# A change to a kernel

A Trainium2 kernel in Tile. Each change is traced through the code before it is run; then its result is given, and at the end why.

## The inputs

From the reference program:

~~~python
D_MODEL = 1024
BATCH = 1
SEQ = 512
DEPTH = 2
N_MIXERS = 2
N_A = (DEPTH + 1) // 2
N_B = DEPTH // 2
D_RNN = D_MODEL
LRU_BLOCKS = 16
LRU_BW = D_RNN // LRU_BLOCKS
LRU_CONV = 4
LRU_C = 8.0
RWKV_N = 64
RWKV_H = D_MODEL // RWKV_N
R_DECAY = 64
R_AAA = 64
R_GATE = 160
GN_EPS = 64e-5
D_FF = 3 * D_MODEL
FFN_CONV = 3
RMS_EPS = 1e-6
kernel_name = 'hybrid_rglru_rwkv7_convffn'
_drawn_inputs = setup_inputs
def setup_inputs(seed: int = 0) -> dict:
    key = jax.random.key(seed)
    ks = iter(jax.random.split(key, 48))
    f32 = jnp.float32
    nrm = lambda shape, scale: jax.random.normal(next(ks), shape, f32) * scale
    uni = lambda shape, lo, hi: jax.random.uniform(next(ks), shape, f32, lo, hi)
    d = D_MODEL
    u_a = uni((N_A, D_RNN), 0.9, 0.999)
    a_init = u_a ** (1.0 / LRU_C)
    return {
        'x': nrm((BATCH, SEQ, d), 1.0),
        'lru_norm': 1.0 + nrm((N_A, d), 0.02),
        'lru_w_in': nrm((N_A, d, 2 * D_RNN), d ** -0.5),
        'lru_b_in': nrm((N_A, 2 * D_RNN), 0.01),
        'lru_conv_w': nrm((N_A, LRU_CONV, D_RNN), LRU_CONV ** -0.5),
        'lru_conv_b': nrm((N_A, D_RNN), 0.01),
        'lru_gate_w': nrm((N_A, 2, LRU_BLOCKS, LRU_BW, LRU_BW), LRU_BW ** -0.5),
        'lru_gate_b': nrm((N_A, 2, LRU_BLOCKS, LRU_BW), 0.01),
        'lru_lambda': jnp.log(a_init) - jnp.log1p(-a_init),
        'lru_w_out': nrm((N_A, D_RNN, d), D_RNN ** -0.5),
        'lru_b_out': nrm((N_A, d), 0.01),
        'rwkv_norm': 1.0 + nrm((N_B, d), 0.02),
        'rwkv_mix': uni((N_B, 6, d), 0.0, 1.0),
        'rwkv_w_rkv': nrm((N_B, 3, d, d), d ** -0.5),
        'rwkv_w0': uni((N_B, d), -5.0, -1.0),
        'rwkv_w1': nrm((N_B, d, R_DECAY), d ** -0.5),
        'rwkv_w2': nrm((N_B, R_DECAY, d), 0.1 * R_DECAY ** -0.5),
        'rwkv_a0': nrm((N_B, d), 0.1),
        'rwkv_a1': nrm((N_B, d, R_AAA), d ** -0.5),
        'rwkv_a2': nrm((N_B, R_AAA, d), 0.1 * R_AAA ** -0.5),
        'rwkv_g1': nrm((N_B, d, R_GATE), d ** -0.5),
        'rwkv_g2': nrm((N_B, R_GATE, d), R_GATE ** -0.5),
        'rwkv_k_k': 0.85 + nrm((N_B, d), 0.05),
        'rwkv_k_a': 1.0 + nrm((N_B, d), 0.05),
        'rwkv_r_k': nrm((N_B, RWKV_H, RWKV_N), 0.1),
        'rwkv_ln_w': 1.0 + nrm((N_B, d), 0.02),
        'rwkv_ln_b': nrm((N_B, d), 0.01),
        'rwkv_w_out': nrm((N_B, d, d), d ** -0.5),
        'ffn_norm': 1.0 + nrm((DEPTH, d), 0.02),
        'ffn_w_up': nrm((DEPTH, d, 2 * D_FF), d ** -0.5),
        'ffn_conv_w': nrm((DEPTH, FFN_CONV, D_FF), FFN_CONV ** -0.5),
        'ffn_conv_b': nrm((DEPTH, D_FF), 0.01),
        'ffn_w_down': nrm((DEPTH, D_FF, d), D_FF ** -0.5),
        'final_norm': 1.0 + nrm((d,), 0.02),
    }
def setup_inputs(seed=0):
    import zlib
    import numpy as np
    out = dict(_drawn_inputs(seed))
    spreads = {}
    factors = {'lru_norm': 3.71,
     'lru_gate_b': 8.0,
     'lru_b_out': 16.467,
     'rwkv_norm': 3.418,
     'rwkv_w1': 8.0,
     'rwkv_w2': 8.0,
     'rwkv_a0': 2.97,
     'rwkv_a1': 3.14,
     'rwkv_a2': 3.123,
     'rwkv_k_k': 3.48,
     'rwkv_ln_w': 50.344,
     'rwkv_ln_b': 64.0,
     'ffn_conv_b': 28.751,
     'final_norm': 8.036,
     'ffn_norm': 8.0}
    for name, (base, spread) in spreads.items():
        noise = np.random.default_rng([zlib.crc32(name.encode()), seed]).standard_normal(out[name].shape)
        drawn = base * np.exp(spread * noise) if base else spread * noise
        out[name] = __import__('jax').numpy.asarray(drawn.astype(out[name].dtype))
    for name, factor in factors.items():
        out[name] = (out[name] * factor).astype(out[name].dtype)
    return out
~~~

## The kernel

This version passes the check below. Parts that the changes do not touch are left out, as marked.

~~~python
from contextlib import ExitStack
import concourse.bass as bass
import concourse.tile as tile
from concourse import mybir
from concourse.masks import make_identity
F32 = mybir.dt.float32
F32R = mybir.dt.float32r
AF = mybir.ActivationFunctionType
ALU = mybir.AluOpType
AX = mybir.AxisListType
PSUM = bass.MemoryType.PSUM
DRAM = bass.MemoryType.DRAM
NOSYNC = mybir.DependencyInfo(mybir.DependencyClass.NoSync, mybir.DependencyReason.DATA)
P = 128
D = 1024
T = 512
KB = D // P
DFF = 3072
FB = DFF // P
C = 64
NC = T // C
EPS = 1e-6
# ... lines 23 to 40 stand in the diff
    def mm3(self, ps, w, x, start, stop, more=False):
        wh, wl = w
        xh, xl = x
        mm = lambda *a, **kw: self.nc.tensor.matmul(ps, *a, skip_group_check=more, **kw)
        mm(wh, xh, start=start, stop=False)
        mm(wh, xl, start=False, stop=False)
        mm(wl, xh, start=False, stop=stop)
    def push(self, task, lane=0):
        self.tasks[lane].append(task)
    def background(self, n, lane=0):
        tasks = self.tasks[lane]
        self.due[lane] += n
        while self.due[lane] >= 1:
            self.due[lane] -= 1
            while tasks and next(tasks[0], None) is None:
                tasks.pop(0)
    def need(self, what):
        while what not in self.done:
            self.background(1)
    def drain(self):
        for lane, tasks in enumerate(self.tasks):
            while tasks:
                self.background(1, lane)
        self.due = [0, 0, 0]
    def bank(self, name="ps"):
        return self.psum.tile([P, 512], F32, tag="bank", name=name, bufs=8)
    def b4(self, dt, shape, name):
        return self.xsp.tile([P] + list(shape), dt, tag="b4", name=name, bufs=N4)
    def pair(self, name):
        t = self.b4(F32R, (2, T), name)
        return t[:, 0], t[:, 1]
    def split(self, src, hi, lo, dve=False, pin=False):
        put = (self.nc.vector.tensor_copy if dve else self.nc.scalar.copy)(hi, src)
        if pin:
            self.tc.keep_in_program_order(put)
        self.nc.vector.tensor_tensor(lo, src, hi.bitcast(F32), ALU.subtract)
    def plan_weights(self):
# ... lines 78 to 85 stand in the diff
            for g in groups:
# ... lines 87 to 93 stand in the diff
                    a = lambda i, j: piece(up, j * 512, (1 - i) * DFF + n * 256, 4)
                    if n in HALVES:
                        for first, more in (((0, 0), None), ((1, 1), (1, 0)), ((0, 1), None), ((1, 0), (0, 0)), ((1, 1), None)):
                            plan.append((a(*first), 4, True, more and a(*more)))
                    else:
                        for i, j in ((1, 0), (0, 0), (1, 1), (0, 1)):
                            plan.append((a(i, j), 4, False, None))
                self.quads.append(len(plan))
            def dd(row, n):
                for g in range(2):
                    for k in range(0, n, 2):
                        add(dn, row + k * P, g * 512)
            gu(0)
            for six in range(1, 6):
                gu(six)
# ... lines 109 to 125 stand in the diff
        self.n_load = self.n_split = self.n_used = 0
    def weights_load(self, upto):
        while self.n_load < min(upto, len(self.plan)):
# ... lines 129 to 135 stand in the diff
            self.n_load += 1
    def weights_split(self, upto, pin=False):
        while self.n_split < min(upto, len(self.plan)):
            i = self.n_split
            if self.plan[i][2]:
                self.n_split += 1
                continue
            self.weights_load(i + 1)
            raw = self.loaded.pop(i)
            k = self.plan[i][1]
            hi = self.b4(F32R, (k, D // k), f"wh{i}")
            lo = self.b4(F32R, (k, D // k), f"wl{i}")
            for j in range(k) if i == 0 else [slice(0, k)]:
                self.split(raw[:, j], hi[:, j], lo[:, j], pin=pin)
            self.splitted[i] = (hi, lo)
            self.n_split += 1
    def next_weights(self, ahead=2):
        while self.plan[self.n_used][2]:
            self.n_used += 1
        i = self.n_used
        self.weights_load(i + 3)
# ... lines 157 to 159 left out
    def project_gen(self, xs, evac, nob=4, kb=8, kc=2, join=2, early=None, x0=0, ahead=2):
        pss = [self.bank(f"acc{o}") for o in range(nob)]
        n = kb // kc
        for cs in [[c] for c in range(n - join)] + [list(range(max(n - join, 0), n))]:
            first = early and cs[0] == 0
            ws = [self.next_weights(1 if first else ahead) for _ in cs]
            if first:
                (wh, wl), = ws
                for o in range(nob):
                    self.mm3(pss[o], (wh[:, 0, o * P : (o + 1) * P], wl[:, 0, o * P : (o + 1) * P]), xs[0], True, False)
                early()
                self.weights_split(2, pin=True)
            for o in range(nob):
                for c, (wh, wl) in zip(cs, ws):
                    for k in range(1 if first else 0, kc):
                        kk = c * kc + k
                        self.mm3(pss[o], (wh[:, k, o * P : (o + 1) * P], wl[:, k, o * P : (o + 1) * P]),
                                 xs[x0 + kk], kk == 0, kk == kb - 1)
                        if k % 2:
# ... lines 179 to 181 left out
                            half = len(cs) == 2 and 2 * o + 2 == nob and k == kc - 1 and c == cs[-1]
                            yield c + 1 if last else c if half else 0
    def project(self, *args, after=None, rate=2, rate1=0, **kw):
        for c in self.project_gen(*args, **kw):
            self.background(rate)
            self.background(rate1, 1)
            if c and after:
                after(c - 1)
    def setup(self):
        self.tasks, self.due, self.done = ([], [], []), [0, 0, 0], set()
        nc, tc, ctx = self.nc, self.tc, self.ctx
        self.const = ctx.enter_context(tc.tile_pool(name="const", bufs=1))
        self.psum = ctx.enter_context(tc.tile_pool(name="psum", bufs=1, space=PSUM))
        self.xsp = ctx.enter_context(tc.tile_pool(name="xsp", bufs=1))
        dram = ctx.enter_context(tc.tile_pool(name="dram", bufs=1, space=DRAM))
        self.xd = dram.tile([P, KB, T], F32, name="xd")
        self.tgd = dram.tile([160, T], F32, name="tgd")
        c = self.const
        self.x = c.tile([P, KB, T], F32, tag="x", name="x", bufs=1)
        c.tile([P, 24], F32, name="pad")
        self.ident = c.tile([P, P], F32, name="ident")
        make_identity(nc, self.ident)
        self.inv_d = c.tile([P, 1], F32, name="inv_d")
        nc.vector.memset(self.inv_d, 1.0 / D)
        self.mhalf = c.tile([P, 1], F32, name="mhalf")
        nc.scalar.mul(self.mhalf, self.inv_d, -0.5 * D)
        self.pv = c.tile([P, 4 * P], F32, name="pv")
        self.col = {}
        for g, group in enumerate(PARAMS):
            r = 0
# ... lines 212 to 242 stand in the diff
        nc.vector.tensor_scalar(self.om, self.vec("rwkv_mix", 0, 48), -1.0, 1.0, ALU.mult, ALU.add)
        nc.vector.tensor_scalar(self.oka, self.vec("rwkv_k_a", 0, 8), -1.0, 1.0, ALU.mult, ALU.add)
        nc.vector.tensor_scalar(self.nkk, self.vec("rwkv_k_k", 0, 8), -1.0, None, ALU.mult)
        yield 1
    def vec(self, name, i, n=1):
        c = self.col[name] + i
# ... lines 249 to 262 stand in the diff
            nc.scalar.activation(self.sqacc, xb, AF.Square)
        else:
            sq = self.xsp.tile([P, T], F32, tag="sq", name="sq", bufs=3)
            nc.scalar.activation(sq, xb, AF.Square)
            nc.vector.tensor_tensor(self.sqacc, self.sqacc, sq, ALU.add)
    def norm_end(self, rbs):
        nc = self.nc
        ps = self.bank("ssq")
        for b in range(4):
            nc.tensor.matmul(ps[:, b : b + 1], self.sqacc[:, b * P : (b + 1) * P], self.inv_d, start=True, stop=True)
        ms = self.xsp.tile([P, 4], F32, tag="ms", name="ms", bufs=2)
        nc.vector.tensor_scalar(ms, ps[:, :4], EPS, None, ALU.add)
        yield from self.inverse_root(ms, rbs)
    def inverse_root(self, ms, rbs):
        nc = self.nc
        rs = self.rs = self.xsp.tile([P, 4], F32, tag="rs", name="rs", bufs=2)
        nc.gpsimd.tensor_tensor(rs, ms, self.mhalf.to_broadcast([P, 4]), ALU.pow)
        yield 1
        pb = self.bank("rbc")
        for b in range(4):
            nc.tensor.matmul(pb[:, b * P : (b + 1) * P], rs[:, b : b + 1].to_broadcast([P, P]), self.ident, start=True, stop=True)
        rb = self.xsp.tile([P, T], F32, tag="sq", name="rb", bufs=3)
        nc.scalar.copy(rb, pb)
        rbs.append(rb)
# ... lines 287 to 343 stand in the diff
            gl = pool.tile([P, 8, P], F32R, name="gl")
            nsp, sp, hsp, cb2, nb, gbi = (pool.tile([P, 8], F32, name=n) for n in ("nsp8", "sp8", "hsp8", "cb2", "nb", "gbi"))
            half = lambda e: slice(e * 64, e * 64 + 64)
            inorder = {}
            def behind(name, ins):
                if name in inorder:
                    tc.add_manual_dep(ins.ins, inorder[name].ins.name, NOSYNC, reason="tables")
                return ins
            def gate_weights():
                lam = self.vec("lru_lambda", 0, 8)
                y, s, s2 = (pool.tile([P, 8], F32, name=n) for n in ("spy", "sps", "sps2"))
                nc.scalar.activation(y, lam, AF.Abs)
                nc.scalar.activation(y, y, AF.Exp, scale=-1.0)
                nc.vector.tensor_scalar(s, y, 2.0, None, ALU.add)
                nc.vector.reciprocal(s, s)
                nc.vector.tensor_tensor(s, s, y, ALU.mult)
                nc.vector.tensor_tensor(s2, s, s, ALU.mult)
                nc.vector.tensor_scalar(sp, s2, 1.0 / 17, None, ALU.mult)
                yield 1
                for j in range(7, 0, -1):
                    nc.vector.scalar_tensor_tensor(sp, sp, 1.0 / (2 * j + 1), s2, ALU.add, ALU.mult)
                nc.vector.tensor_scalar(sp, sp, 1.0, None, ALU.add)
                yield 1
                nc.vector.tensor_tensor(sp, sp, s, ALU.mult)
                nc.vector.tensor_scalar(sp, sp, 16.0, None, ALU.mult)
                nc.vector.tensor_scalar(s, lam, -8.0, 0.0, ALU.mult, ALU.max)
                nc.vector.tensor_tensor(sp, sp, s, ALU.add)
                nc.vector.tensor_scalar(nsp, sp, -1.0, None, ALU.mult)
                nc.vector.tensor_scalar(hsp, sp, 0.5, None, ALU.mult)
                bu = self.vec("lru_b_in", 8, 8)
                nc.vector.tensor_tensor(cb2, self.vec("lru_conv_w", 0, 8), self.vec("lru_conv_w", 8, 8), ALU.add)
                for j in range(2, 4):
                    nc.vector.tensor_tensor(cb2, cb2, self.vec("lru_conv_w", 8 * j, 8), ALU.add)
                nc.vector.tensor_tensor(cb2, cb2, bu, ALU.mult)
                nc.vector.tensor_tensor(cb2, cb2, self.vec("lru_conv_b", 0, 8), ALU.add)
                nc.vector.tensor_scalar(nb, bu, -1.0, None, ALU.mult)
                yield 1
                for e in range(2):
# ... lines 382 to 410 stand in the diff
                nc.vector.tensor_tensor(u[:, 3:], ps, rbs[0], ALU.mult)
            def gates(b):
                u = us.pop(b)
                xr = t("xr", 3)
                cw = lambda j: self.vec("lru_conv_w", j * 8 + b)
                nc.vector.tensor_scalar(xr, u[:, 0:T], cw(0), cb2[:, b : b + 1], ALU.mult, ALU.add)
# ... lines 417 to 424 left out
                for j, (w, x) in enumerate(((gh, xh), (gh, xl), (gl, xh))):
                    for e in range(2):
                        nc.tensor.matmul(ps[e], w[half(e), b, :], x[half(e)], start=j == 0, stop=j == 2, tile_position=(e * 64, 0))
                yield 1
                r, i, th = t("r", 6), t("i", 9), t("th", 6)
                for e in range(2):
                    h, o = half(e), half(1 - e)
                    behind("exp", nc.scalar.activation(r[h], ps[e][h], AF.Sigmoid, bias=self.vec("lru_gate_b", b)[h]))
                    behind("exp", nc.scalar.activation(i[h], ps[e][o], AF.Sigmoid, bias=gbi[o, b : b + 1]))
                yield 1
                inorder["th"] = behind("exp", nc.scalar.activation(th, r, AF.Tanh, scale=hsp[:, b : b + 1]))
                nc.vector.tensor_tensor(i, i, xr, ALU.mult)
                st[b] = (r, i, th)
                yield 1
            def recur(bs):
                for b in bs:
                    inorder["sqrt"] = behind("th", nc.scalar.activation(st[b][2], st[b][2], AF.Sqrt))
                    nc.vector.tensor_tensor(st[b][1], st[b][1], st[b][2], ALU.mult)
                    yield 1
                for b in bs:
                    r, i, th = st[b]
                    last = behind("sqrt", nc.scalar.activation(r, r, AF.Exp, scale=nsp[:, b : b + 1]))
# ... lines 447 to 452 left out
            def branch(b, ps):
                yn[b] = t("yn", 4)
                nc.vector.tensor_tensor(yn[b], ps, rbs[0], ALU.mult)
            def gated(bs):
                for b in bs:
                    behind("exp", nc.scalar.activation(yn[b], yn[b], AF.Gelu_apprx_tanh, bias=self.vec("lru_b_in", b)))
                    yield 1
                for b in bs:
                    hs = st[b][1]
                    nc.vector.tensor_tensor(hs, hs, yn[b], ALU.mult)
                    if b % 2:
                        oh, ol = self.pair("out")
                    else:
                        ox = pool.tile([P, 2, T], F32R, tag="out", name="out", bufs=4)
                        oh, ol = ox[:, 0], ox[:, 1]
                    self.split(hs, oh, ol)
                    outs[b] = (oh, ol)
                    yield 1
            self.push(blocks())
            for g in range(2):
                self.project(xs, lambda o, ps: take(g * 4 + o, ps), after=None if g else first, rate=1.2, join=2 if g else 1,
                             early=None if g else lambda: block(1))
                for b in (0, 1, 2, 3) if g == 0 else (4, 5):
                    self.push(gates(b))
            self.push(recur(range(4)))
            for b in (6, 7):
                self.push(gates(b))
            self.push(recur(range(4, 8)))
            for g in range(2):
                self.project(xs, lambda o, ps: branch(g * 4 + o, ps), rate=1.9)
                self.push(gated(range(g * 4, g * 4 + 4)))
            xs2 = {}
            self.norm_begin()
            def fin(b, ps):
                xb = self.x[:, b, :]
                nc.vector.scalar_tensor_tensor(xb, ps, self.vec("lru_b_out", b), xb, ALU.add, ALU.add)
                xs2[b] = self.norm_block(b, self.vec("ffn_norm", b))
            for g in range(2):
                self.project(outs, lambda o, ps: fin(g * 4 + o, ps), rate=1.7)
        return xs2
    def ffn(self, l, xs, finish, after=None):
        nc, tc = self.nc, self.tc
        last = l == 1
        with tc.tile_pool(name=f"ffn{l}", bufs=1) as pool:
            def t(tag, bufs, dt=F32, n=T):
                return pool.tile([P, n], dt, tag=tag, name=tag, bufs=bufs)
            rbs, norm = [], []
# ... lines 500 to 504 left out
            if last:
                xtok = pool.tile([P, 4, D], F32, name="xtok")
            def by_tokens():
                for b in range(4):
                    for h in range(2):
                        ps = self.bank("xtk")
                        for j in range(4):
                            nc.tensor.transpose(ps[:, j * P : (j + 1) * P], self.x[:, h * 4 + j, b * P : (b + 1) * P], self.ident)
                        nc.scalar.copy(xtok[:, b, h * 512 : (h + 1) * 512], ps)
                        yield 1
            def start(c):
                if c == 0:
                    norm.append(self.norm_end(rbs))
                    next(norm[0])
                elif c == 1:
                    next(norm[0])
                    if last:
                        self.push(by_tokens())
# ... lines 523 to 525 left out
            gain = lambda b: self.vec("ffn_norm", l * 8 + b)
            def operands():
                n1, t2, t3, t4 = sums
                def parts(t, k, f):
                    nc.scalar.copy(t[:, 0, k], f)
                    nc.vector.tensor_tensor(t[:, 1, k], f, t[:, 0, k].bitcast(F32), ALU.subtract)
                stt = nc.vector.scalar_tensor_tensor
                minus = pool.tile([P, 4], F32, name="minus")
                nc.vector.tensor_scalar(minus, self.vec("ffn_norm", l * 8 + 4, 4), -1.0, None, ALU.mult)
                for k in range(4):
                    x1, x2 = self.x[:, k, :], self.x[:, 4 + k, :]
                    d, f = two(t("s", 7)), two(t("s", 7))
                    nc.scalar.mul(d[:, 0], x1[:, H:], gain(k))
                    stt(d[:, 1], x1[:, 0:H], gain(k), d[:, 0], ALU.mult, ALU.subtract)
                    parts(n1, k, d[:, 1])
                    stt(f[:, 0], x2[:, H:], minus[:, k : k + 1], d[:, 1], ALU.mult, ALU.subtract)
                    parts(t2, k, f[:, 0])
                    stt(f[:, 1], x2[:, 0:H], minus[:, k : k + 1], f[:, 0], ALU.mult, ALU.subtract)
                    parts(t4, k, f[:, 1])
                    stt(d[:, 1], x2[:, H:], gain(4 + k), d[:, 0], ALU.mult, ALU.subtract)
                    parts(t3, k, d[:, 1])
                op = {i: [tuple(part[:, h] for part in xs[k + k0][:2]) for k in range(4)]
# ... lines 548 to 552 left out
            def hidden(n):
                if last and n // 2 % 2:
                    if n == 2:
                        self.drain()
# ... lines 557 to 564 left out
            class Pair:
# ... lines 566 to 578 left out
                def room(pair):
                    pair.hid = hidden(pair.n)
                    hids.extend((pair.hid[:, e, 0], pair.hid[:, e, 1]) for e in range(2))
            class Whole(Pair):
                order = (("G0", "U0", "G1", "U1"), ())
                def weights(pair, p):
# ... lines 585 to 607 left out
            class Halves(Pair):
                order = ((1, 5, 6, 2, 7), (3, 4))
                def weights(pair, p):
# ... lines 611 to 677 left out
            def products(upto, more=2):
                while True:
# ... lines 680 to 683 left out
                    if p == "G0" and n + 1 in HALVES:
                        self.weights_load(quads[n + 1] + 4)
# ... lines 686 to 693 left out
            def down(n, b0, blocks, between, then):
                final = n == 11
                pieces = blocks // 2
                for g in range(2):
                    if last:
                        pss = [self.bank(f"acc{o}") for o in range(4)]
                        end = final and g == 1
                        for cs in [range(pieces)] if g else [(i,) for i in range(pieces)]:
# ... lines 702 to 704 left out
                            for b in range(4):
                                s = slice(b * P, (b + 1) * P)
                                for m in (slice(0, 256), slice(256, 512)) if end and b == 3 else (slice(0, 512),):
# ... lines 708 to 715 left out
                                    if cs[-1] == pieces - 1:
# ... lines 717 to 724 left out
                    else:
                        def ev(o, ps):
# ... lines 727 to 729 left out
                            if final:
                                finish(b, room)
                        def hook(c):
                            if not g and c == 0:
                                between()
                            elif not g and c == pieces - 1:
                                then()
                        self.project(hids, ev, kb=blocks, join=2 if g else 1, rate=0.5 if final else 2, after=hook, x0=b0)
            rooms = []
            def room(b):
                if b % 2 == 0:
                    rooms.append(pool.tile([P, 2, 2, T], F32R, tag="xt", name="hx", bufs=4))
                return rooms[-1][:, b % 2, 0], rooms[-1][:, b % 2, 1]
            for n in range(3, 12, 2):
                products((n, 7))
                if n == 11 and not last:
                    self.norm_begin()
                    self.push(self.lora_weights())
                down(n, 2 * n - 6, 4 if n < 11 else 8, lambda: products((n, 4)), lambda: ahead(at[0] + 2))
            if not last:
                after()
# ... lines 751 to 765 stand in the diff
            t = self.b4(F32, (KB, P), "lt")
            scaled(t[:, :, 0:64], wa[:, :, 0:64], v, 3, 64)
            scaled(t[:, :, 64:128], wa[:, :, 64:128], v, 4, 64)
            yield 1
            hi, lo = self.b4(F32R, (KB, P), key), self.b4(F32R, (KB, P), key)
            self.split(t, hi, lo)
# ... lines 772 to 778 stand in the diff
        s = self.b4(F32R, (KB, 2, 64), "g2")
        self.split(t, s[:, :, 0], s[:, :, 1])
        self.lora["g2"] = s
        yield 1
        for key, v in (("g0", self.om), ("g1", mix)):
            t = self.b4(F32, (KB, P), "lt")
            scaled(t, g, v, 5, P)
            yield 1
            hi, lo = self.b4(F32R, (KB, P), key), self.b4(F32R, (KB, P), key)
            self.split(t, hi, lo)
            self.lora[key] = (hi, lo)
            yield 1
    def rwkv(self):
        nc, tc = self.nc, self.tc
        x = self.x
        with tc.tile_pool(name="rbig", bufs=1) as big:
            big.tile([P, 32], F32, name="pad")
            PC = big.tile([P, KB, NC], F32, name="PC")
            selk = big.tile([P, KB, 32], F32, name="selk")
            early = [big.tile([P, 2, 2, T], F32R, tag=f"LT{i}", name=f"early{i}", bufs=1) for i in range(2)]
            again = lambda name, *shape, dt=F32: big.tile([P] + list(shape), dt, tag=name, name=name, bufs=1)
            self.LT, self.big = lambda i: again(f"LT{i}", 32, C), big
            with tc.tile_pool(name="rl", bufs=1) as pool:
# ... lines 802 to 804 left out
            with tc.tile_pool(name="rk", bufs=1) as pool:
                mv = self.rwkv_krv(pool, mk, mr, AR, BK, PC, selk, LTs)
            with tc.tile_pool(name="rch", bufs=1) as pool:
                return self.rwkv_chunks(pool, mv, AR, BK, PC, selk, LTs, again)
    def mix(self, i, cb, at=None, late=False, dve=(False, False)):
        nc, h = self.nc, self.x
        mt = self.xsp.tile([P, T], F32, tag="sq", name="mt", bufs=3)
        v = self.om[:, i * 8 + cb : i * 8 + cb + 1]
        if dve[0]:
            nc.vector.tensor_scalar(mt, h[:, cb, :], v, None, ALU.mult)
        else:
            m = nc.scalar.mul(mt, h[:, cb, :], v)
            if late:
                self.tc.keep_in_program_order(m)
        nc.vector.scalar_tensor_tensor(mt[:, 1:], h[:, cb, : T - 1], self.vec("rwkv_mix", i * 8 + cb), mt[:, 1:], ALU.mult, ALU.add)
        hi, lo = at or self.pair("mix")
        self.split(mt, hi, lo, dve[1])
        return hi, lo
    def mixes(self, i, out):
        for cb in range(len(out), KB):
            out.append(self.mix(i, cb, late=True, dve=(False, True) if i == 0 else (True, False)))
# ... lines 826 to 835 left out
    def rwkv_lora(self, xs):
        nc = self.nc
        self.drain()
        L = self.lora
        w = lambda key, cb: (L[key][0][:, cb, :], L[key][1][:, cb, :])
        ps = {}
        self.mk, rbs = [], []
        norm = self.norm_end(rbs)
        def first(*keys):
            for key in keys:
                ps[key] = self.bank("l" + key)
            for cb in range(KB):
                for key in keys:
# ... lines 849 to 860 left out
                nc.vector.scalar_tensor_tensor(self.x[:, cb, :], self.x[:, cb, :], self.vec("rwkv_norm", cb), rbs[0], ALU.mult, ALU.mult)
# ... lines 862 to 868 left out
        self.first = ps, rb
    def rwkv_lora_k(self, pool, AR, BK, early):
        nc, I = self.nc, self.I
        (ps, rb), mk = self.first, self.mk
        def shifted(cur, old, name):
            f = pool.tile([P, T], F32, tag="lf", name=name, bufs=2)
            g = pool.tile([P, T + 1], F32, tag="lo", name=name, bufs=1)
# ... lines 876 to 887 left out
        nc.vector.scalar_tensor_tensor(self.x[:, 7, :], self.x[:, 7, :], self.vec("rwkv_norm", 7), rb, ALU.mult, ALU.mult)
# ... lines 889 to 895 left out
            f3 = pool.tile([P, T + 1], F32, tag="lo", name="lf3", bufs=1)[0:32]
# ... lines 897 to 905 left out
        def second():
# ... lines 907 to 911 left out
            for name in ("w2", "a2"):
                raw = self.b4(F32, (D,), "l2raw")
# ... lines 914 to 945 left out
        self.drain()
        return mk, mr
    def rwkv_krv(self, pool, mk, mr, AR, BK, PC, selk, LTs):
# ... lines 949 to 962 left out
                nc.gpsimd.tensor_copy(selk[hb, b, e : e + 1], self.vec("rwkv_r_k", b)[hb])
# ... lines 964 to 974 left out
        def prepare(g):
            ssq = self.bank("ssq")
            sqs = []
            for j in range(4):
# ... lines 979 to 984 left out
                sq, pinv, fac, kp = two[:, j % 2], t("pinv", 2), t("fac", 1), t("kp", 1)
# ... lines 986 to 996 left out
                nc.vector.scalar_tensor_tensor(a, a, self.vec("rwkv_k_k", b), bytok(kp), ALU.mult, ALU.mult)
# ... lines 998 to 1010 left out
            pv = pt.rearrange("p (c j w) -> p c j w", c=4, w=32)[:, :, :, 0:2]
# ... lines 1012 to 1067 left out
    def solve(self, H, AR, BK, LTs):
        nc = self.nc
        half = lambda i: slice(i * 64, i * 64 + 64)
# ... lines 1071 to 1079 left out
        for c in range(0, 4, 2):
# ... lines 1081 to 1089 left out
            for h in range(2):
                pv = pvs[h]
# ... lines 1092 to 1101 left out
        X = self.b4(F32, (32, 32), "X")
# ... lines 1103 to 1123 left out
        lo = [slice(q * 64, q * 64 + 32) for q in range(2)]
        hi = [slice(q * 64 + 32, q * 64 + 64) for q in range(2)]
        bank = lambda name: self.bank(name).rearrange("p (u s) -> p u s", s=32)
        for g in range(2):
            us = slice(g * 16, g * 16 + 16)
# ... lines 1129 to 1136 left out
        for g in range(2):
            us = slice(g * 16, g * 16 + 16)
# ... lines 1139 to 1146 left out
    def rwkv_chunks(self, pool, mv, AR, BK, PC, selk, LTs, again):
        nc, tc, I = self.nc, self.tc, self.I
        V = self.x.rearrange("p k t -> p (k t)").rearrange("p (c n) -> p c n", c=4)
        half = lambda i: slice(i * 64, i * 64 + 64)
# ... lines 1151 to 1176 left out
        def groups(n):
# ... lines 1178 to 1227 left out
        def step(n, between):
# ... lines 1229 to 1235 left out
            flat = lambda t: t.rearrange("p i h t -> p i (h t)")
# ... lines 1237 to 1291 left out
        def tail(H, c2):
            y = ytok[H, c2].rearrange("p b (h i) -> p (b h) i", h=2)
            wide = lambda ap: ap.unsqueeze(2).to_broadcast([P, 8, C])
            sm = lambda name: self.xsp.tile([P, 8, C], F32, tag="sq", name=name, bufs=3)
# ... lines 1296 to 1299 left out
            sq = sm("ysq")
# ... lines 1301 to 1338 left out
            bt = self.xsp.tile([P, T], F32, tag="sq", name="bt", bufs=3)
# ... lines 1340 to 1347 left out
        def gate_weights():
            tg, tg2, w, w2 = (self.b4(F32, (n,), "g2raw") for n in (T, T, D, D))
            nc.sync.dma_start(tg, self.tgd[0:P, :])
            nc.sync.dma_start(w, I["rwkv_g2"][0, 0:P])
            for e in range(3):
                r = slice(e * 32, e * 32 + 32)
                nc.sync.dma_start(tg2[r], self.tgd[P:160, :])
                nc.sync.dma_start(w2[r], I["rwkv_g2"][0, P:160])
            for _ in range(6):
                yield 1
            tgs = self.pair("tgs")
            self.split(tg, *tgs)
            yield 1
            ts, ws = self.b4(F32R, (T,), "tgs2")[0:96], self.b4(F32R, (D,), "g2s")[0:96]
            for t, raw, r in ((ts, tg2, slice(32, 64)), (ws, w2, slice(64, 96))):
                nc.scalar.copy(t, raw[0:96])
                nc.vector.tensor_tensor(t[r], raw[r], t[r].bitcast(F32), ALU.subtract)
            yield 1
            wp = self.b4(F32R, (D,), "g2h"), self.b4(F32R, (D,), "g2l")
            self.split(w, *wp)
            g2.extend([tgs, ts, wp, ws])
            yield 1
# ... lines 1370 to 1377 left out
            yb = self.xsp.tile([P, T], F32, tag="sq", name="yg", bufs=3)
# ... lines 1379 to 1383 left out
        def first_half():
# ... lines 1385 to 1388 left out
            xs = [ys[b] for b in range(4)]
# ... lines 1390 to 1421 left out
        for n in range(N + 1):
            while n == NC - 1 and self.tasks[1]:
                self.background(1, 1)
            if n == NC:
                self.drain()
# ... lines 1427 to 1429 left out
            step(n, trail)
            m = n - 1
            if m > 0 and m % 2:
                tails.append(tail(m // NC, m % NC // 2))
                next(tails[-1])
            if n == NC + 1:
                self.push(first_half(), 1)
        trail()
        gp = [gate_mm(b) for b in range(4, 8)]
        self.background(3, 1)
        trail()
        self.background(1, 1)
        gate_mul(4, gp[0])
        self.drain()
        for i in range(1, 4):
            gate_mul(4 + i, gp[i])
        self.norm_begin()
        xs = {}
        def fin(b, ps):
            nc.vector.tensor_tensor(self.x[:, b, :], xr[:, b, :], ps, ALU.add)
            xs[b] = self.norm_block(b, self.vec("ffn_norm", 8 + b))
        yb = [ys[4 + b] for b in range(4)]
        for g in range(4):
            self.project(yb, lambda o, ps: fin(g * 2 + o, ps), 2, 4, 4)
        return xs
    def run(self):
# ... lines 1456 to 1458 left out
        xs = self.lru()
        hs = []
        def spill(b, room):
            nc.sync.dma_start(self.xd[:, b, :], self.x[:, b, :])
            hs.append(self.norm_block(b, self.vec("rwkv_norm", b), room(b)))
        self.ffn(0, xs, spill, lambda: self.rwkv_lora(hs))
        xs = self.rwkv()
        fgs = []
        def finish(b, n, xt, pool):
            if not fgs:
                fgs.append(pool.tile([P, 2, D], F32, tag="xt", name="fg", bufs=4)[:, 0])
                nc.gpsimd.dma_start(fgs[0], self.I["final_norm"].unsqueeze(0).to_broadcast([P, D]))
                fgs.append(pool.tile([P, 4, 6], F32, name="fss"))
            fg, ss = fgs[0], fgs[1][:, b]
            part = {0: 0, 512: 1, 768: 2}[n.start]
            end = n.stop == D
            sq = self.xsp.tile([P, T], F32, tag="sq", name="fsq", bufs=3)
            nc.scalar.activation(sq[:, 0 : n.stop - n.start], xt[:, n], AF.Square, scale=D**-0.5, accum_out=ss[:, part : part + 1])
            if part == 0:
                nc.vector.tensor_scalar(ss[:, 3:4], ss[:, 0:1], EPS, None, ALU.add)
# ... lines 1479 to 1486 left out
            for i in range(2):
# ... lines 1488 to 1490 left out
                elif i:
                    nc.vector.tensor_scalar(xt[:, c], xt[:, c], ss[:, 4:5], None, ALU.mult)
                else:
                    nc.scalar.mul(xt[:, c], xt[:, c], ss[:, 4:5])
                (nc.sync if i else nc.scalar).dma_start(self.out[0, b * P : (b + 1) * P, c], xt[:, c])
        self.ffn(1, xs, finish)
# ... lines 1497 to 1514 stand in the diff
    with tile.TileContext(nc) as tc:
        hybrid_kernel(tc, aps, out)
    r = _run(nc, [arrays], core_ids=[0])
    return r.results[0]["out_0_dram"]
~~~

## The check

Each version is built for the chip and then run in the instruction-level simulator with its race detector on. The run must end, and the outputs must be finite and agree with the reference within bounds. A version can fail by a data race, a semaphore race, a deadlock, NaN or inf, wrong values, a read of memory that it has not written, or a refusal by the build. The simulator fills memory that was never written with NaN and refuses most reads of bytes that still belong to an earlier tile. Tile gives a tile its slot at its first write; tiles of one tag take their slots in the order in which the code first writes them, while other ready work may be reordered; a deadlock over slots is found when the kernel is built. The race detector takes semaphore waits and drains, with what follows from them, as order. Queue order serves between TensorE's matmuls and transposes, except in the row-tile case below; on another engine it does not order a compute instruction's write after an earlier compute instruction's read, whatever the distance. It also counts as data races, when nothing orders them, two engines on one PSUM bank and 32-partition quadrant, reads included; two matmuls from different row tiles of one tiling mode into one bank and quadrant; and two Pool instructions in which different Q7 cores both read or both write the same 16 partitions, the cores being counted from each operand's start partition. A wait on an engine's compute instruction covers its earlier compute instructions. Most reads of SBUF or PSUM bytes last written under another tensor's name are refused, padding included.

## Change 1, to the kernel above

~~~diff
--- before.py
+++ after.py
@@ -23,18 +23,40 @@
 GN_EPS = 64e-5
 DECAY_C = 0.6065306597126334
 N4 = 21
-WARM2 = 20
-WARM = 14
+WARM = 19
 HALVES = (3, 5, 7, 9, 11)
 PARAMS = [
     [("lru_b_in", 16), ("lru_conv_w", 32), ("lru_conv_b", 8),
      ("lru_gate_b", 16), ("lru_lambda", 8), ("lru_b_out", 8),
-     ("rwkv_norm", 8), ("rwkv_w0", 8), ("rwkv_a0", 8), ("rwkv_k_k", 8)],
+     ("rwkv_norm", 8), ("rwkv_w0", 8), ("rwkv_a0", 8), ("rwkv_k_k", 8), ("lru_norm", 8)],
     [("rwkv_mix", 48), ("rwkv_k_a", 8), ("rwkv_r_k", 8), ("rwkv_ln_w", 8),
      ("rwkv_ln_b", 8), ("ffn_norm", 16)],
     [("ffn_conv_w0", 72), ("ffn_conv_b0", 24)],
     [("ffn_conv_w1", 72), ("ffn_conv_b1", 24)],
 ]
+def pieces():
+    def full(name, lead, groups):
+        for g in groups:
+            for k in range(0, 8, 2):
+                yield name, lead, k * P, g * 512, 2
+    yield from full("lru_w_in", (0,), [2, 3, 0, 1])
+    yield from full("lru_w_out", (0,), [0, 1])
+    for i in (1, 0):
+        yield from full("rwkv_w_rkv", (0, i), [0, 1])
+    for g in range(4):
+        for k in range(0, 8, 4):
+            yield "rwkv_w_rkv", (0, 2), k * P, g * 256, 4
+    for h in range(2):
+        for g in range(4):
+            yield "rwkv_w_out", (0,), h * 512, g * 256, 4
+    for l in range(2):
+        for n in range(12):
+            for j in range(2):
+                for i in range(2):
+                    yield "ffn_w_up", (l,), j * 512, (1 - i) * DFF + n * 256, 4
+        for k in range(0, FB, 2):
+            for g in range(2):
+                yield "ffn_w_down", (l,), k * P, g * 512, 2
 class Kernel:
     def __init__(self, ctx, tc, I, out):
         self.ctx, self.tc, self.nc, self.I, self.out = ctx, tc, tc.nc, I, out
@@ -78,8 +100,9 @@
         I = self.I
         plan = []
         self.quads = []
+        index = {key: i for i, key in enumerate(pieces())}
         def piece(w, r0, c0, k):
-            return w[r0 : r0 + k * P, c0 : c0 + D // k].rearrange("(k p) c -> p k c", p=P)
+            return I["weights"][index[w + (r0, c0, k)]].rearrange("p (k c) -> p k c", k=k)
         def add(w, r0, c0, k=2):
             plan.append((piece(w, r0, c0, k), k, False, None))
         def full(w, groups, rows=8):
@@ -87,7 +110,7 @@
                 for k in range(0, rows, 2):
                     add(w, k * P, g * 512)
         def ffn(l):
-            up, dn = I["ffn_w_up"][l], I["ffn_w_down"][l]
+            up, dn = ("ffn_w_up", (l,)), ("ffn_w_down", (l,))
             def gu(six):
                 for n in range(2 * six, 2 * six + 2):
                     self.quads.append(len(plan))
@@ -109,17 +132,17 @@
                 if six < 5:
                     dd((six - 1) * 512, 4)
             dd(2048, 8)
-        full(I["lru_w_in"][0], [2, 3, 0, 1])
-        full(I["lru_w_out"][0], [0, 1])
+        full(("lru_w_in", (0,)), [2, 3, 0, 1])
+        full(("lru_w_out", (0,)), [0, 1])
         ffn(0)
         for i in (1, 0):
-            full(I["rwkv_w_rkv"][0, i], [0, 1])
+            full(("rwkv_w_rkv", (0, i)), [0, 1])
         for g in range(4):
             for k in range(0, 8, 4):
-                add(I["rwkv_w_rkv"][0, 2], k * P, g * 256, 4)
+                add(("rwkv_w_rkv", (0, 2)), k * P, g * 256, 4)
         for h in range(2):
             for g in range(4):
-                add(I["rwkv_w_out"][0], h * 512, g * 256, 4)
+                add(("rwkv_w_out", (0,)), h * 512, g * 256, 4)
         ffn(1)
         self.plan = plan
         self.loaded, self.splitted = {}, {}
@@ -129,7 +152,13 @@
             i = self.n_load
             src, k, _, more = self.plan[i]
             raw = self.b4(F32, (k, D // k), f"raw{i}")
-            self.nc.sync.dma_start(raw, src)
+            if i:
+                self.nc.sync.dma_start(raw, src)
+            else:
+                for j in range(k):
+                    self.nc.sync.dma_start(raw[:, j], src[:, j])
+                    if j == 0:
+                        self.nc.sync.dma_start(self.pv[:, 0:P], self.I["params"][:, 0:P])
             if more is not None:
                 self.nc.gpsimd.dma_start(raw, more, accum_op=ALU.add)
             self.loaded[i] = raw
@@ -212,31 +241,8 @@
             for name, n in group:
                 self.col[name] = g * P + r
                 r += n
-    def load_params(self):
-        nc, I = self.nc, self.I
-        raw = self.xsp.tile([P, 4, P], F32, tag="sq", name="pvraw", bufs=3)
-        nc.vector.memset(raw, 0.0)
-        for g, group in enumerate(PARAMS):
-            r = 0
-            for name, n in group:
-                if name.startswith("ffn_conv"):
-                    src = I[name[:-1]][int(name[-1])]
-                else:
-                    src = I[name]
-                dims = " ".join("abcde"[: len(src.shape)])
-                flat = src.rearrange(f"{dims} -> ({dims})") if len(src.shape) > 1 else src
-                nc.gpsimd.dma_start(raw[r : r + n, g, :], flat.rearrange("(r p) -> r p", p=P))
-                r += n
-        self.pvraw = raw
-    def params_group(self, g):
-        ps = self.bank("pvps")
-        self.nc.tensor.transpose(ps[:, :P], self.pvraw[:, g, :], self.ident)
-        self.nc.vector.tensor_copy(self.pv[:, g * P : (g + 1) * P], ps[:, :P])
     def params_rest(self):
         nc = self.nc
-        for g in range(1, 4):
-            self.params_group(g)
-            yield 1
         self.om = self.const.tile([P, 48], F32, name="om")
         self.oka = self.const.tile([P, 8], F32, name="oka")
         self.nkk = self.const.tile([P, 8], F32, name="nkk")
@@ -249,14 +255,17 @@
         return self.pv[:, c : c + n]
     def norm_begin(self):
         self.sqacc = self.xsp.tile([P, T], F32, tag="sq", name="sqacc", bufs=3)
-    def norm_block(self, cb, gain, room=None):
+    def scaled_block(self, cb, gain, room=None):
         nc = self.nc
         xb = self.x[:, cb, :]
         hi, lo = room or self.pair(f"xs{cb}")
         nc.scalar.mul(hi, xb, gain)
         nc.vector.scalar_tensor_tensor(lo, xb, gain, hi.bitcast(F32), ALU.mult, ALU.subtract)
+        return hi, lo
+    def norm_block(self, cb, gain, room=None):
+        x = self.scaled_block(cb, gain, room)
         self.squares(cb)
-        return hi, lo
+        return x
     def squares(self, cb):
         nc, xb = self.nc, self.x[:, cb, :]
         if cb == 0:
@@ -287,57 +296,37 @@
         yield 1
     def load_x(self):
         nc = self.nc
-        x = self.I["x"][0].rearrange("(b p) d -> p b d", p=P)
-        xin = [self.b4(F32, (4, 256), f"xin{i}") for i in range(4)]
-        ln = self.const.tile([P, 8], F32, name="ln")
-        lnr = self.xsp.tile([P, T], F32, tag="sq", name="lnr", bufs=3)[0:8, 0:P]
-        nc.sync.dma_start(lnr, self.I["lru_norm"].rearrange("a (r p) -> (a r) p", p=P))
-        for i in range(4):
-            if i == 0:
-                nc.sync.dma_start(xin[0][:, :, 0:P], x[:, :, 0:P])
-                self.weights_load(1)
-                nc.sync.dma_start(xin[0][:, :, P:], x[:, :, P : 2 * P])
-                continue
-            nc.sync.dma_start(xin[i], x[:, :, i * 256 : (i + 1) * 256])
-            if i < 3:
-                self.weights_load(i + 1)
-        self.load_params()
+        xT = self.I["xT"]
+        nc.scalar.dma_start(self.x[:, 0], xT[:, 0])
+        self.weights_load(1)
+        nc.sync.dma_start(self.x[:, 1], xT[:, 1])
+        for i in range(1, 4):
+            self.weights_load(i + 1)
+            nc.sync.dma_start(self.x[:, 2 * i : 2 * i + 2], xT[:, 2 * i : 2 * i + 2])
+        nc.sync.dma_start(self.pv[:, P:], self.I["params"][:, P:])
         ps = self.bank("warm")
-        def warm(n):
-            for i in range(n):
-                nc.tensor.transpose(ps[:, i % 4 * P : i % 4 * P + P], self.ident, self.ident)
-        warm(WARM)
-        ps = self.bank("lnps")
-        nc.tensor.transpose(ps[:, :8], lnr, self.ident[0:8, 0:8])
-        nc.vector.tensor_copy(ln, ps[:, :8])
-        self.ssq = self.const.tile([P, 4, 4], F32, name="ssq4")
+        for i in range(WARM):
+            nc.tensor.transpose(ps[:, i % 4 * P : i % 4 * P + P], self.ident, self.ident)
+        self.norm_begin()
         xs = []
         def block(cb):
-            ps = self.bank("xT")
-            for b in range(4):
-                nc.tensor.transpose(ps[:, b * P : (b + 1) * P], xin[cb // 2][:, b, cb % 2 * P : cb % 2 * P + P], self.ident)
-            hi, lo = self.pair(f"xs{cb}")
-            nc.scalar.mul(hi, ps, ln[:, cb : cb + 1])
-            nc.vector.scalar_tensor_tensor(lo, ps, ln[:, cb : cb + 1], hi.bitcast(F32), ALU.mult, ALU.subtract)
-            xs.append((hi, lo))
-            (nc.scalar.copy if cb < 4 else nc.vector.tensor_copy)(self.x[:, cb, :], ps)
-        def squares(i):
-            for b in range(4):
-                sq = self.xsp.tile([P, 256], F32, tag="sq", name="sqin", bufs=3)
-                self.tc.keep_in_program_order(nc.scalar.activation(sq, xin[i][:, b, :], AF.Square, accum_out=self.ssq[:, b, i : i + 1]))
-        return xs, block, squares, warm
+            xs.append(self.scaled_block(cb, self.vec("lru_norm", cb)))
+        return xs, block
     def lru(self):
         nc, tc, I = self.nc, self.tc, self.I
-        xs, block, squares, warm = self.load_x()
+        xs, block = self.load_x()
         with tc.tile_pool(name="lru", bufs=1) as pool:
             def t(tag, bufs, dt=F32, n=T):
                 return pool.tile([P, n], dt, tag=tag, name=tag, bufs=bufs)
             block(0)
             self.weights_split(1)
-            warm(WARM2)
             def blocks():
                 for cb in range(2, KB):
                     block(cb)
+                    self.squares(cb - 2)
+                    yield 1
+                for cb in range(KB - 2, KB):
+                    self.squares(cb)
                     yield 1
             pool.tile([P, 56], F32, name="pad")
             gh = pool.tile([P, 8, P], F32R, name="gh")
@@ -382,29 +371,26 @@
                     nc.scalar.copy(gbi[half(1 - e)], self.vec("lru_gate_b", 8, 8)[half(e)])
                 yield from self.params_rest()
                 graw = self.b4(F32, (8, P), "graw")
-                for g in range(2):
-                    for e in range(2):
-                        src = I["lru_gate_w"][0, g].rearrange("(b e) c d -> e c b d", e=2)[e]
-                        nc.sync.dma_start(graw[half(e), :, half(g ^ e)], src)
+                nc.sync.dma_start(graw, I["gates"])
                 yield 1
                 yield 1
                 self.split(graw, gh, gl)
                 yield 1
-            st, us, rbs, root = {}, {}, [], []
+            st, us, rbs = {}, {}, []
+            def scale():
+                root = self.norm_end(rbs)
+                for step in (0, 1, 0, 0, 1):
+                    if step:
+                        next(root)
+                    yield 1
             def first(c):
-                if c < 2:
-                    squares(2 * c)
-                    squares(2 * c + 1)
-                    if c == 1:
-                        self.params_group(0)
-                        self.push(gate_weights())
-                        ms = self.xsp.tile([P, 4], F32, tag="ms", name="ms", bufs=2)
-                        nc.vector.tensor_reduce(ms, self.ssq, AX.X, ALU.add)
-                        nc.vector.tensor_scalar(ms, ms, 1.0 / D, EPS, ALU.mult, ALU.add)
-                        root.append(self.inverse_root(ms, rbs))
-                        next(root[0])
+                if c == 1:
+                    self.drain()
+                    self.push(scale())
+                    self.push(gate_weights())
                 elif c == 2:
-                    next(root[0])
+                    while not rbs:
+                        self.background(1)
             def take(b, ps):
                 u = us[b] = t("u", 4, n=T + 3)
                 nc.vector.tensor_copy(u[:, 0:3], nb[:, b : b + 1].to_broadcast([P, 3]))
@@ -751,15 +737,12 @@
     def lora_weights(self):
         nc, I = self.nc, self.I
         self.lora = {}
-        def rows(name):
-            return I[name][0].rearrange("(k p) c -> p k c", p=P)
         def scaled(t, raw, vec, i, n):
             v = vec[:, i * 8 : i * 8 + 8].unsqueeze(2).to_broadcast([P, KB, n])
             nc.vector.tensor_tensor(t, raw, v, ALU.mult)
         wa, gg2 = self.b4(F32, (KB, P), "waraw"), self.b4(F32, (KB, 32), "g2raw")
-        nc.sync.dma_start(wa[:, :, 0:64], rows("rwkv_w1"))
-        nc.sync.dma_start(wa[:, :, 64:128], rows("rwkv_a1"))
-        nc.sync.dma_start(gg2, rows("rwkv_g1")[:, :, P:160])
+        nc.sync.dma_start(wa, I["lora"][:, :, 0:P])
+        nc.sync.dma_start(gg2, I["lora"][:, :, 2 * P :])
         yield 1
         mix = self.vec("rwkv_mix", 0, 48)
         for key, v in (("wa0", self.om), ("wa1", mix)):
@@ -772,7 +755,7 @@
             self.lora[key] = (hi, lo)
             yield 1
         g = self.b4(F32, (KB, P), "graw")
-        nc.sync.dma_start(g, rows("rwkv_g1")[:, :, 0:P])
+        nc.sync.dma_start(g, I["lora"][:, :, P : 2 * P])
         t = self.b4(F32, (KB, 64), "lt")
         scaled(t[:, :, 0:32], gg2, self.om, 5, 32)
         scaled(t[:, :, 32:64], gg2, mix, 5, 32)
@@ -1497,18 +1480,39 @@
 def hybrid_kernel(tc, I, out):
     with ExitStack() as ctx:
         Kernel(ctx, tc, I, out).run()
-_INS = ["x", "lru_norm", "lru_w_in", "lru_b_in", "lru_conv_w", "lru_conv_b", "lru_gate_w", "lru_gate_b", "lru_lambda",
-        "lru_w_out", "lru_b_out", "rwkv_norm", "rwkv_mix", "rwkv_w_rkv", "rwkv_w0", "rwkv_w1", "rwkv_w2", "rwkv_a0",
-        "rwkv_a1", "rwkv_a2", "rwkv_g1", "rwkv_g2", "rwkv_k_k", "rwkv_k_a", "rwkv_r_k", "rwkv_ln_w", "rwkv_ln_b",
-        "rwkv_w_out", "ffn_norm", "ffn_w_up", "ffn_conv_w", "ffn_conv_b", "ffn_w_down", "final_norm"]
+_INS = ["rwkv_w2", "rwkv_a2", "rwkv_g2", "rwkv_ln_w", "final_norm"]
+def layouts(inputs):
+    import numpy as np
+    a = {name: np.asarray(inputs[name]) for name in inputs}
+    columns = np.zeros((4, P, P), np.float32)
+    for g, group in enumerate(PARAMS):
+        r = 0
+        for name, n in group:
+            src = a[name[:-1]][int(name[-1])] if name.startswith("ffn_conv") else a[name]
+            columns[g, r : r + n] = src.reshape(n, P)
+            r += n
+    rows = lambda w: w.reshape(-1, P, w.shape[-1]).transpose(1, 0, 2)
+    gates = np.zeros((2, 64, 8, 2, 64), np.float32)
+    for g in range(2):
+        w = a["lru_gate_w"][0, g].reshape(8, 2, 64, 64)
+        for e in range(2):
+            gates[e, :, :, g ^ e] = w[:, e].transpose(1, 0, 2)
+    return {
+        "xT": rows(a["x"][0].T),
+        "params": columns.transpose(2, 0, 1).reshape(P, 4 * P),
+        "gates": gates.reshape(P, 8, P),
+        "lora": rows(np.concatenate([a["rwkv_w1"][0], a["rwkv_a1"][0], a["rwkv_g1"][0]], axis=1)),
+        "weights": np.stack([rows(a[name][lead][r0 : r0 + k * P, c0 : c0 + D // k]).reshape(P, D) for name, lead, r0, c0, k in pieces()]),
+        **{name: a[name] for name in _INS},
+    }
 def kernel(**inputs):
     import numpy as _np
     import concourse.bacc as _bacc
     from concourse.bass_utils import run_bass_kernel_spmd as _run
     nc = _bacc.Bacc("TRN2", target_bir_lowering=False, num_devices=1)
     arrays, aps = {}, {}
-    for name in _INS:
-        a = _np.ascontiguousarray(inputs[name])
+    for name, a in layouts(inputs).items():
+        a = _np.ascontiguousarray(a)
         arrays[f"in_{name}_dram"] = a
         aps[name] = nc.dram_tensor(f"in_{name}_dram", a.shape, mybir.dt.from_np(a.dtype), kind="ExternalInput").ap()
     out = nc.dram_tensor("out_0_dram", (1, T, D), F32, kind="ExternalOutput").ap()
~~~

### Trace

1. The diff, hunk by hunk.
 - Constants: `WARM2` goes, `WARM = 19`, `lru_norm` joins group 0 of `PARAMS`, and a `pieces()` generator is added.
 - `plan_weights`: slices come from `I["weights"][index[...]]`.
 - `weights_load`: piece 0 goes in `k` DMAs, with a DMA to `self.pv[:, 0:P]`.
 - `load_params`, `params_group` and three yields of `params_rest` go.
 - `norm_block` is split into `scaled_block` and `squares`.
 - `load_x`: DMAs write `self.x` from `xT`, `self.pv[:, P:]` is loaded, and `norm_begin` takes a tile of tag `sq`.
 - `lru`: `blocks` gains squares, `gates` is one DMA, `scale()` is a new task, and `first` is rewritten.
 - `lora_weights` reads `I["lora"]`.
 - `layouts` builds the host arrays.

2. Does group 0 still fit 128 columns? 16+32+8+16+8+8+8+8+8+8 = 120, plus 8 makes 128. `lru_norm` starts at column 120, and `pv[:, 120 + cb]` ends at 127. It fits exactly.

3. Does every key exist in `index`? `w + (r0, c0, k)` with `("lru_w_in", (0,))` gives `("lru_w_in", (0,), 0, 1024, 2)` first, which `full(..., [2, 3, 0, 1])` yields. For `ffn_w_up` both sides use `j * 512, (1 - i) * DFF + n * 256, 4`. For `ffn_w_down`, `row + k * P` with row a multiple of 512 and k even gives multiples of 256, up to 2048 + 768 = 2816. `pieces` runs k to 22, which is also 2816. Keys match.

4. Are the values the same? `rows` gives `[P, k, D // k]`, reshaped to 1024 columns and reopened by `"p (k c) -> p k c"`. `gates[e, :, :, g ^ e]` flattens to partition `e*64 + c` and columns `half(g ^ e)`, as the removed DMAs had it. `lora` is 64 + 64 + 160 = 288 columns: 0:128 is w1 and a1, 128:256 is `g1[:, 0:128]`, and 256:288 is the last 32. `params` transposes to `[p, g, r]`. The layouts hold.

5. Who writes `pv` and `x` before use? `weights_load(1)` issues `raw[:, 0]`, then `pv[:, 0:P]`, then `raw[:, 1]`; `load_x` issues `pv[:, P:]`. Both precede `block(0)` in the code, so Tile orders the readers behind the DMAs. `xT[:, 2 * i : 2 * i + 2]` covers blocks 2 to 7, with 0 and 1 separate. All of `x` is written.

6. Does tag `sq`, with 3 buffers, jam? `sqacc` is first written by `squares(0)`, and `sq` is first written for cb 1 to 7. Each temporary is released by its add into `sqacc`. `rb` then takes a slot. At most two or three are live, and the first writes follow code order. No cycle appears here.

7. Are the operands `xs[2..7]` made in time? With g = 0, `join=1` gives cs = [0], [1], [2], [3], and `kc=2` gives one yield per o, four per c, each calling `background(1.2)`. After c = 0, 4.8 is due, so 4 steps run: blocks 2, 3, 4, 5. c = 1 needs 2 and 3. In c = 1 five more steps are due (0.8 + 4.8 = 5.6), so blocks 6 and 7 and the last squares finish. `first(1)` calls `self.drain()`, which leaves the task list empty and `self.due = [0, 0, 0]`. The operands are ready.

8. Is `rbs[0]` ready for `take`? `first(1)` does `self.push(scale())`, then `self.push(gate_weights())`, both in lane 0, which `background` serves from `tasks[0]` first. c = 2: due goes 1.2, 1.4, 1.6, 1.8, one step each, leaving 0.8. These are four steps of `scale`: `(0, 1, 0, 0)`. `first(2)` runs `while not rbs: self.background(1)`: due 1.8, one step, the fifth item, `next(root)`, which runs the broadcast matmuls and `rbs.append(rb)`. The loop ends with due 0.8. So `rbs[0]` exists before c = 3.

9. How far is `gate_weights` at that point? The five steps all went to `scale`, which still sits at the head of the lane, suspended at its last yield. `gate_weights` has had zero steps. What does `take` need? `nc.vector.tensor_copy(u[:, 0:3], nb[:, b : b + 1].to_broadcast([P, 3]))`. `nb` is written only by `nc.vector.tensor_scalar(nb, bu, -1.0, None, ALU.mult)` in `gate_weights`, after its second yield, hence in its third step.

10. When does `take(0)` run? In c = 3, with `kk == kb - 1` for o = 0, k = 1. The lines that call `evac` (179 to 181) are left out, but they stand under `if k % 2:` ahead of `yield c + 1 if last else ...`, and that yield is the last statement of `project_gen`. The evacuation of o therefore comes before the yield of o. No background call lies between `first(2)` and the evacuation of o = 0; `next_weights`, as far as printed, loads and splits weights only. So `take(0)` reads `nb[:, 0:1]` with no earlier write in the code.

11. Do later trips catch up? After the yield of o = 0, due is 2.0 (at least 1.99), giving one or two steps: `scale` is popped and `gate_weights` makes its first one or two segments. At o = 1 `take(1)` still lacks the third step. Even a late write could not help column 0, since Tile would put the write behind the earlier read.

12. Did the earlier version have this order? Its `first` did not drain, and nothing stood ahead of `gate_weights`. After c = 1, 9.6 had been due, leaving 0.6; c = 2 added 4.8, so five steps of `gate_weights` ran before c = 3, and three write `nb`. The five `scale` steps and the reset of `due` consume exactly that slack. The count agrees with the passing code.

13. The remaining places: `params_rest` reads `pv` columns loaded by DMA, `graw` is filled whole by one DMA, and `gates(b)` is pushed behind `gate_weights` in the same lane. Nothing else stands out.

14. Forecast: the layouts, the parameter loads and the norm scale hold, but `take(0)` reads `nb` before any instruction writes it, on every schedule because the code order itself is wrong. The first failure expected is a read of memory never written. A refusal at build time for a tile without a slot, or NaN, is the lesser alternative.

Verdict before the run: it reads memory that it has not written, or goes out of bounds (chance of passing: 6 in 100).

### Result

The version read memory that it had not written, or went out of bounds.

~~~text
RuntimeError: Attempt to read data for sbuf tensor nb_136 (id: 25) accessed memory that's uninitialized
~~~

## Trying a fix

Steps 9 to 11 found this fault. The message's `nb_136` is the tile `nb`: `take(0)` copies `nb[:, 0:1]`, while its only write sits in the third step of `gate_weights`, behind five `scale` steps. The repair must write it before that copy, so it belongs in `first(1)`, outside the task queue.

~~~diff
--- before.py
+++ after.py
@@ -366,5 +366,4 @@
                 nc.vector.tensor_tensor(cb2, cb2, bu, ALU.mult)
                 nc.vector.tensor_tensor(cb2, cb2, self.vec("lru_conv_b", 0, 8), ALU.add)
-                nc.vector.tensor_scalar(nb, bu, -1.0, None, ALU.mult)
                 yield 1
                 for e in range(2):
@@ -387,4 +386,5 @@
                 if c == 1:
                     self.drain()
+                    nc.vector.tensor_scalar(nb, self.vec("lru_b_in", 8, 8), -1.0, None, ALU.mult)
                     self.push(scale())
                     self.push(gate_weights())
~~~

`first(1)` runs two chunks before `take(0)`, and its source columns come with the `pv[:, 0:P]` load, so every `take` reads a written `nb`; no tile is added. `gate_weights` still lags by two steps into g = 1. About eleven steps precede `take(4)`, leaving nine for `gates`, likely enough to free the four `u` slots in turn. Left-out yields and space or slot faults hidden until now are the main risk. Chance of passing: 80 in 100.

The patched version passed the check.

The pass confirms that with `nb` written in `first(1)` every `take` reads written bytes; the patched version was not run on a chip. The patch cures the fault and gives up no part of the change: `scale` stays at the head of the lane and one Vector instruction moves forward. The forecast's slot count rested on left-out yields in `gates`. Pushing `gate_weights` ahead of `scale` is another place to mend, not run.

## Why change 1 failed

A tile must be written in code order before it is read, and with generator tasks that order is set by how many steps each task receives. The rule comes from the message and from the code's order. Before the change, `gate_weights` headed the lane after c = 1 and had run five steps by c = 3. A chip would be harmed too: the first three columns of `u` would take whatever bytes lie in `nb`'s slot (not run).

The trace in hindsight. The forecast was right; steps 8 to 10 decided it. Step 12 overstates one thing: "the reset of `due` consume exactly that slack". The five `scale` steps alone do it; without the reset, 0.6 + 4.8 also gives five steps, all to `scale`. Step 10 rested on the left-out lines 179 to 181 for the evacuation's place; the result fits that but does not test it, since the one or two `gate_weights` steps at the yield of o = 0 would not have reached the third. The result settles the doubt in step 14 over a build refusal or NaN. By itself it does not test the values in steps 2 to 6, but the patched version, which keeps that code unchanged and passed, bears them out.

To carry over. When a new generator task is queued ahead of another in a lane paced by a rate, recount the steps that the later task receives before the first use of each tile it writes.
